# A change to a kernel

A Trainium2 kernel in Tile. Each change is traced through the code before it is run; then its result is given, and at the end why.

## The inputs

From the reference program:

~~~python
D_MODEL = 1024
BATCH = 1
SEQ = 256
DEPTH = 2
F32 = jnp.float32
CTX_LEN = 256
GRID_W = 64
N_EVEN = (DEPTH + 1) // 2
N_ODD = DEPTH // 2
N_MOD = 6
NORM_EPS = 1e-6
ML_HEADS = 4
ML_DH = 128
ML_W = ML_HEADS * ML_DH
ML_CHUNK = 64
AT_HEADS = 8
AT_KV = 2
AT_G = AT_HEADS // AT_KV
AT_DH = 64
AT_W = AT_HEADS * AT_DH
AT_KVW = AT_KV * AT_DH
Q_BLOCK = 128
ROPE_THETA = 10000.0
ROPE_NF = AT_DH // 4
EV_SPLITS = (ML_W, 2 * ML_W, 3 * ML_W, 4 * ML_W, 4 * ML_W + 4 * ML_HEADS,
             4 * ML_W + 4 * ML_HEADS + AT_W, 4 * ML_W + 4 * ML_HEADS + AT_W + AT_KVW)
EV_IN = 4 * ML_W + 4 * ML_HEADS + AT_W + 2 * AT_KVW
EV_MIX = ML_W + AT_W
S5_W = 512
S5_GSIZE = 16
S5_GROUPS = S5_W // S5_GSIZE
S5_N = 64
S5_CHUNK = 128
SSD_HEADS = 8
SSD_P = 64
SSD_W = SSD_HEADS * SSD_P
SSD_G = 2
SSD_N = 128
SSD_CONV = 3
SSD_CHUNK = 128
SSD_CONV_CH = SSD_W + 2 * SSD_G * SSD_N
OD_SPLITS = (S5_W, S5_W + SSD_W, S5_W + SSD_W + SSD_CONV_CH)
OD_MIX = S5_W + SSD_W
MOE_GROUPS = 4
~~~

The reference program's inputs, by name, type and shape:

~~~text
x: float32 [1, 256, 1024]
c: float32 [1, 1024]
ctx: float32 [1, 256, 1024]
c_ctx: float32 [1024]
ada_w: float32 [2, 1024, 6144]
ada_b: float32 [2, 6144]
norm_mix: float32 [2, 1024]
norm_ffn: float32 [2, 1024]
ev_w_in: float32 [1, 1024, 2832]
ev_w_out: float32 [1, 1024, 1024]
ml_gate_b: float32 [1, 16]
ml_norm: float32 [1, 512]
at_q_norm: float32 [1, 64]
at_k_norm: float32 [1, 64]
od_w_in: float32 [1, 1024, 2064]
od_w_out: float32 [1, 1024, 1024]
s5_a_re: float32 [1, 2, 32, 64]
s5_a_im: float32 [1, 2, 32, 64]
s5_log_dt: float32 [1, 2, 32]
s5_b_re: float32 [1, 2, 32, 64, 16]
s5_b_im: float32 [1, 2, 32, 64, 16]
s5_c_re: float32 [1, 2, 32, 16, 64]
s5_c_im: float32 [1, 2, 32, 16, 64]
s5_d: float32 [1, 512]
s5_glu_w: float32 [1, 512, 512]
s5_glu_b: float32 [1, 512]
ssd_conv_w: float32 [1, 3, 1024]
ssd_conv_b: float32 [1, 1024]
ssd_dt_bias: float32 [1, 2, 8]
ssd_a_log: float32 [1, 2, 8]
ssd_d: float32 [1, 8]
ssd_norm: float32 [1, 512]
moe_gr_w: float32 [2, 1024, 4]
moe_gr_b: float32 [2, 4]
moe_er_w: float32 [2, 1024, 16]
moe_er_b: float32 [2, 16]
moe_w_gate: float32 [2, 16, 1024, 512]
moe_w_up: float32 [2, 16, 1024, 512]
moe_w_down: float32 [2, 16, 512, 1024]
~~~

## The kernel

This version passes the check below. Parts that the changes do not touch are left out, as marked.

~~~python
import math
from itertools import chain, cycle
from contextlib import ExitStack, contextmanager
import concourse.bass as bass
import concourse.tile as tile
from concourse import mybir
from concourse._compat import with_exitstack
from concourse.bass import ds
F32 = mybir.dt.float32
F32R = mybir.dt.float32r
BF = mybir.dt.bfloat16
I32 = mybir.dt.int32
# ... lines 13 to 17 left out
DRAM = bass.MemoryType.DRAM
D = 1024
KD = 8
T = 512
# ... lines 22 to 24 left out
class Net:
    def __init__(self, ctx, tc, a):
        self.tc, self.nc, self.a = tc, tc.nc, a
        self.n, self.shsc, self.md, self.mcol, self.bgw, self.pools = 0, {}, {}, {}, iter(()), []
        ctx.enter_context(tc.manual_schedule(engines={mybir.EngineType.SP}))
        self.const = ctx.enter_context(tc.tile_pool(name="const", bufs=1))
        self.dr = ctx.enter_context(tc.tile_pool(name="dr", bufs=1, space=DRAM))
    @contextmanager
    def sub(self, name, **sb):
        with self.tc.tile_pool(name=name, bufs=1, reuse_waits="tile") as p:
            self.pools.append((p, sb))
            yield
            self.pools.pop()
    @contextmanager
    def phase(self, name, ps, **sb):
        with self.tc.tile_pool(name=name + "s", bufs=2, reuse_waits="tile") as self.sm, self.sub(name, **sb), \
                self.tc.tile_pool(name=name + "p", bufs=1, space=PSUM, reuse_waits="tile") as self.pp:
            self.npb = ps
            yield
    def nm(self, s):
        self.n += 1
        return f"{s}_{self.n}"
    def t(self, tag, shape, dt=F32):
        p, sb = next(x for x in reversed(self.pools) if tag in x[1])
        if isinstance(sb[tag], str):
            return self.t(sb[tag], shape, dt)
# ... lines 51 to 56 stand in the diff
        return self.pp.tile(list(shape), dt, name=self.nm("ps"), tag=tag, bufs=self.npb[tag])
    def split(self, hi, lo, src, eng=None):
        self.nc.scalar.copy(hi, src)
        (eng or self.nc.vector).tensor_sub(lo, src, hi.bitcast(F32))
    def mm3(self, p, x, y, first, last):
        mm = self.nc.tensor.matmul
        mm(p, x[0], y[0], start=first, stop=False)
        mm(p, x[0], y[1], start=False, stop=False)
        return mm(p, x[1], y[0], start=False, stop=last)
    def rsqrt(self, out, v, scale=1.0):
# ... lines 67 to 72 left out
        for it in range(3):
# ... lines 74 to 77 left out
            nc.vector.scalar_tensor_tensor(zn, t, 3.0, z, op0=ALU.subtract, op1=ALU.mult)
            z, f = zn, f * -2.0
        nc.vector.tensor_scalar(out, z, scale / f, None, op0=ALU.mult)
    def setup(self):
# ... lines 82 to 89 left out
        self.ident = c.tile([128, 128], F32, name="ident")
        nc.vector.tensor_scalar(self.ident, jp, 0.0, None, op0=ALU.is_equal)
# ... lines 92 to 94 left out
    def load_x(self):
        self.xs = [self.const.tile([128, 2, D], F32, name=self.nm("x"), tag="x", bufs=2) for _ in range(2)]
        return [self.nc.sync.dma_start(self.xs[g], self.a[nm][0].rearrange("(i p) f -> p i f", p=128))
                for g, nm in enumerate(("ctx", "x"))]
    def x(self, i):
        return self.xs[i // 2][:, i % 2, :]
    def ada_part(self, l, v):
# ... lines 102 to 104 left out
        for k in range(KD):
            for h in range(2):
                w = self.t("w", [128, D])
                nc.sync.dma_start(w, src[:, k, 2048 * v + D * h:2048 * v + D * h + D])
# ... lines 109 to 115 left out
                yield
        self.part = p
    def ada_a(self, l):
        nc = self.nc
        cols = self.sm.tile([128, 3, KD], F32, name=self.nm("acol"), tag="acol", bufs=1)
        for i in range(2):
            nc.sync.dma_start(cols[:, i, :], self.a["ada_b"][l, i * D:(i + 1) * D].rearrange("(p k) -> p k", k=KD))
        nc.sync.dma_start(cols[:, 2, :], self.a["norm_mix"][l].rearrange("(p k) -> p k", k=KD))
        nc.vector.tensor_scalar(cols[:, 1, :], cols[:, 1, :], 1.0, None, op0=ALU.add)
        yield from self.ada_part(l, 0)
# ... lines 126 to 129 left out
        for b in range(4):
# ... lines 131 to 134 left out
            nc.tensor.transpose(ptv[:, b, :], rows[:, b * 128:(b + 1) * 128], self.ident)
        sh = self.const.tile([128, 2, KD], F32, name=self.nm("sh"), tag="shc", bufs=2)
        sc = self.const.tile([128, 2, KD], F32, name=self.nm("sc"), tag="scc", bufs=2)
        v4 = pt.rearrange("q (b j r) -> q j b r", b=4, j=4)
        for o, j, c in ((sc, 2, 1), (sh, 0, 0)):
# ... lines 140 to 142 left out
            if c:
                nc.vector.tensor_mul(sc, sc, cols[:, 2, None, :].to_broadcast([128, 2, KD]))
        self.shsc[l] = sh, sc
    def ada_b(self, l):
        nc = self.nc
        self.mcol[l] = self.const.tile([128, 2, 2, KD], F32, name=self.nm("mcol"), tag="mcol", bufs=2)
        md = self.md[l] = self.dr.tile([2, 4096], F32, name=self.nm("mod"))
        for b in range(2):
            yield from self.ada_part(l, b + 1)
# ... lines 152 to 171 left out
    def bg(self, n=1000):
        for _ in range(n):
# ... lines 174 to 207 left out
                p = self.ps(tag=("ps", "a", "b")[kp % 3])
# ... lines 209 to 224 left out
    def h1T(self, out, xT, sh, sc, chunked=False):
# ... lines 226 to 245 left out
class Even(Net):
# ... lines 247 to 271 left out
    def in_w(self, src, c0, c1, eng=None, lo="wl"):
        src, n = src.rearrange("(p k) f -> p k f", k=KD), c1 - c0
        return self.split_w([(lambda w, k=k: [(w, src[:, k:k + 4, c0:c1])]) for k in (0, 4)], n, ("wh", lo), eng)
    def split_w(self, loads, n, tags, eng=None, hold=()):
# ... lines 276 to 290 left out
    def attn_prep(self, ax, i, qT, kT, va):
        nc = self.nc
        ss = self.sm.tile([128, 10], F32, name=self.nm("qss"), tag="qss")
        for c0, h0, h1 in ((16, 0, 8), (528, 8, 10)):
# ... lines 295 to 303 left out
        for j, (c0, nh) in enumerate(((16, 8), (528, 2))):
            src = ax[:, c0:c0 + 64 * nh]
            dst = self.t("s2", [128, 512])[:, :64 * nh]
# ... lines 307 to 407 left out
    def mlstm(self, cols, nM, qT, kT, v1, hh):
# ... lines 409 to 411 left out
        for h in range(ML_H):
            W = []
# ... lines 414 to 435 left out
            for sb in range(4):
# ... lines 437 to 439 left out
                for d in range(2):
                    w, offs, _ = W[d]
# ... lines 442 to 444 left out
            for tb in range(4):
                pn = self.ps([128, 2, 129], "b")
                for d in range(2):
                    w, _, where = W[d]
# ... lines 449 to 474 left out
    def even(self, hT, bg):
        nc, src = self.nc, self.a["ev_w_in"][0]
        bg = iter(bg)
# ... lines 478 to 500 left out
        self.yd = self.dr.tile([2 * T, D], F32, name="yd")
# ... lines 502 to 506 left out
        for j, dst in enumerate((qT, kT)):
# ... lines 508 to 542 left out
    def out_proj0(self, mix):
# ... lines 544 to 546 left out
        ws = []
# ... lines 548 to 570 left out
                p = self.ps([128, 256], ("ps", "a")[c4 % 2])
# ... lines 572 to 581 left out
    def layer0(self):
        with self.phase("E", dict(ps=2, a=2, b=2, o=1, d=1), wh=2, wl=2), self.sub("Eh", hT=4), \
# ... lines 584 to 592 left out
            xT = [self.t("m8", [128, 4, T]) for _ in range(2)]
# ... lines 594 to 613 left out
NE = 16
class Moe(Even):
# ... lines 616 to 621 left out
        self.slot = c.tile([128, 96], F32, name="slot")
        nc.gpsimd.iota(self.slot, pattern=[[1, 96]], base=1, channel_multiplier=0, allow_small_or_imprecise_dtypes=True)
# ... lines 624 to 668 left out
    def moe_norm(self, l, j, i, chunk, ss, last):
# ... lines 670 to 676 left out
        xT = self.t("s2", [128, 2, 128])
# ... lines 678 to 707 left out
    def route(self, lg, nt):
        nc, sm = self.nc, self.sm
        bc = lambda ap, *s: ap.to_broadcast(list(s))
# ... lines 711 to 724 left out
        w = self.const.tile([128, 2, nt], F32, name=self.nm("wj"), tag="wj", bufs=1)
# ... lines 726 to 731 left out
        self.OH = OH = []
        for oh in (oh1, oh2):
            o = sm.tile([128, nt, 16], F32, name=self.nm("OH"), tag="OH")
# ... lines 735 to 739 left out
        pr_ = self.ps([128, nt + 1, 16], "tr")
# ... lines 741 to 752 left out
    def ranks(self, nt, V=True):
        nc, sm = self.nc, self.sm
# ... lines 755 to 766 left out
    def slots(self, nt, C, rnd, tag=""):
        nc, sm = self.nc, self.sm
        p = self.ps([C, 32], "tr")
# ... lines 770 to 788 left out
    def expert_w(self, l, e, eng=None):
        nc, a = self.nc, self.a
        eng, self.lastD = iter(eng or [nc.sync] * 6), []
        gu = [[self.t("w", [128, 4, 512]) for _ in range(2)] for _ in range(2)]
        wd = [self.t("w", [128, 2, D]) for _ in range(2)]
        for h in range(2):
            for t, nm in zip(gu, ("moe_w_gate", "moe_w_up")):
                self.lastD.append(next(eng).dma_start(t[h], a[nm][l, ds(e, 1)].rearrange("o (p h k) f -> p (o h) k f", h=2, k=4)[:, h]))
        for h in range(2):
            self.lastD.append(next(eng).dma_start(wd[h], a["moe_w_down"][l, ds(e, 1)].rearrange("o (h p k) f -> (o h) p k f", h=2, k=2)[h]))
        return (lambda k: gu[0][k // 4][:, k % 4, :], lambda k: gu[1][k // 4][:, k % 4, :], lambda h, k: wd[h][:, k, :])
    def gather(self, gi, C):
        nc = self.nc
        xg = self.t("xg", [C, D])
        self.lastG = nc.gpsimd.indirect_dma_start(out=xg, out_offset=None, in_=self.h2d[:, :],
                                                  in_offset=bass.IndirectOffsetOnAxis(ap=gi, axis=0))
        xv = xg.rearrange("q (d b) -> q b d", b=KD)
        xT = self.t("xT", [128, KD, C])
        for q in range(2):
            p = self.ps([128, 4, C], "x")
            for k in range(4):
                nc.tensor.transpose(p[:, k, :], xv[:, 4 * q + k, :], self.ident[:C, :C])
            if q:
                nc.scalar.copy(xT[:, 4:8, :], p)
            else:
                nc.vector.tensor_copy(xT[:, 0:4, :], p)
        return xT
    def expert_up(self, xT, ws, C, tag="s2"):
        nc = self.nc
        wg, wu, _ = ws
        P = self.ps(tag="gu")
        Q = self.ps([128, 256], "gu") if C > 64 else None
        for k in range(KD):
            for j in range(4):
                self.up = nc.tensor.matmul(P[32 * j:32 * j + 32, :], xT[:, k, 32 * (j % 2):32 * (j % 2) + 32], (wg, wu)[j // 2](k),
                                           start=(k == 0), stop=(k == KD - 1))
            for j in range(4 if C > 64 else 0):
                nc.tensor.matmul(Q[32 * j:32 * j + 32, :], xT[:, k, 64:96], (wg, wu)[j // 2](k)[:, (j % 2) * 256:(j % 2) * 256 + 256],
                                 start=(k == 0), stop=(k == KD - 1))
        act = []
        for p, n in ((P, 512), (Q, 256))[:1 + (C > 64)]:
# ... lines 830 to 832 left out
            act.append(s)
        return act
    def expert_down(self, act, ws, si, C):
        nc, wd = self.nc, ws[2]
        tr = self.ps([128, 384], "tr")
        n1 = 384 if C > 64 else 256
        for n in range(4):
            h, kk = divmod(n, 2)
            nc.tensor.transpose(tr[:, n * 64:n * 64 + 64], act[0][:, h * 256 + kk:(h + 1) * 256:2], self.ident[0:64, 0:64])
        for kk in range(2 if C > 64 else 0):
            nc.tensor.transpose(tr[:, 256 + kk * 64:320 + kk * 64], act[1][:, kk::2], self.ident[0:64, 0:64])
        aT = self.t("aT", [128, 384])
        self.lastA = nc.vector.tensor_copy(aT[:, :n1], tr[:, :n1])
        O = self.ps(tag="o")
        O2 = self.ps([128, 256], "o") if C > 64 else None
        for n in range(4):
            h, kk = divmod(n, 2)
            for j in range(4):
                hf, b = divmod(j, 2)
                nc.tensor.matmul(O[32 * j:32 * j + 32, :], aT[:, n * 64 + 32 * b:n * 64 + 32 * b + 32], wd(h, kk)[:, hf * 512:hf * 512 + 512],
                                 start=(n == 0), stop=(n == 3))
            o = 256 + kk * 64 + 32 * h
            for c in range(4 if C > 64 else 0):
                nc.tensor.matmul(O2[32 * c:32 * c + 32, :], aT[:, o:o + 32], wd(h, kk)[:, c * 256:c * 256 + 256],
                                 start=(n == 0), stop=(n == 3))
        y = self.t("y2", [128, 512])
        nc.scalar.copy(y, O)
        self.scatter(y, si[0], 512)
        if C > 64:
            y = self.t("y1", [128, 256])
            nc.vector.tensor_copy(y, O2)
            self.scatter(y, si[1], 256)
    def scatter(self, y, idx, n):
        rows = self.yd.rearrange("t (c f) -> (t c) f", f=n)
# ... lines 867 to 870 left out
        self.scats.append(st)
    def overflow(self, l, tiles, C, ci, g=None):
        nc, nt = self.nc, len(tiles)
        rounds = range(1, -(-nt * 128 // C))
        R, nb = len(rounds), 1 + (C > 64)
        yd, cnt = self.yd, nc.values_load(ci[0:1, 0:1], min_val=0, max_val=nt * 128)
        with self.tc.If(cnt > C):
            self.to_dram(l, nt)
            gt = self.dr.tile([NE, R, C], I32, name=self.nm("gt"))
            st = self.dr.tile([NE, R, 128, nb], I32, name=self.nm("st"))
# ... lines 881 to 885 left out
            with self.tc.For_i(0, NE) as e:
                ws = self.expert_w(l, e)
                gi = self.sm.tile([C, R], I32, name=self.nm("ogi"), tag="ogi", bufs=1)
                nc.gpsimd.dma_start(gi, gt[ds(e, 1)].rearrange("o r c -> c (o r)"))
                si = self.sm.tile([128, R, nb], I32, name=self.nm("osi"), tag="osi", bufs=1)
                nc.gpsimd.dma_start(si, st[ds(e, 1)].rearrange("o r p b -> p (o r) b"))
                for r in range(R):
# ... lines 893 to 900 stand in the diff
        self.yd = self.dr.tile([2 * nt * 128, D], F32, name=self.nm("yd"))
        z = self.t("xg", [128, D])
        nc.gpsimd.memset(z, 0.0)
        if l:
            self.ranks(nt)
            self.h2d = self.dr.tile([nt * 128, D], F32, name=self.nm("h2d"))
        for j in range(nt):
            if l:
                nc.sync.dma_start(self.h2d[j * 128:(j + 1) * 128, :], self.hN[:, j, :])
            for k in range(2):
# ... lines 911 to 930 stand in the diff
            h, kk = divmod(n, 2)
            nc.tensor.transpose(tr[:, n * 64:n * 64 + 64], act[0][:, h * 256 + kk:(h + 1) * 256:2], self.ident[0:64, 0:64])
        for kk in range(2):
            nc.tensor.transpose(tr[:, 256 + kk * 64:320 + kk * 64], act[1][:, kk::2], self.ident[0:64, 0:64])
        aT = self.t("aT", [128, 4, C])
        nc.vector.tensor_copy(aT[:, :, 0:64], tr[:, 0:256].rearrange("p (n s) -> p n s", n=4))
        nc.vector.tensor_copy(aT[:, :, 64:96].rearrange("p (h k) s -> p h k s", h=2), tr[:, 256:384].rearrange("p (k h s) -> p h k s", k=2, h=2))
        y = self.t("w", [C, 2, D], F32R)
        y = [y[:, z, :] for z in range(2)]
        for hf in range(2):
# ... lines 941 to 950 stand in the diff
            self.wj, ci = self.route(self.lg, nt)
            self.ranks(nt)
            gi, si = self.slots(nt, C, 0)
            self.scats = []
            ws[1] = self.expert_w(l, 1, [nc.sync] * 3 + [nc.gpsimd] * 3)
            pre = self.lastD[3:]
            xT, gs = [], []
            for e in range(2):
                xT.append(self.gather(gi[:, e:e + 1], C))
                gs.append(self.lastG)
# ... lines 961 to 963 left out
            act = None
            for e in range(NE):
                if e + 2 < NE:
                    with self.tc.high_priority(offset=200):
                        xT.append(self.gather(gi[:, e + 2:e + 3], C))
                if e not in ws:
                    ws[e] = self.expert_w(l, e)
# ... lines 971 to 1009 stand in the diff
        self.ranks(nt, False)
        p = self.ps([128, 2, 16], "o")
        for j in range(2):
            for i in range(nt):
                o = sm.tile([128, 2, 64], F32, name=self.nm("oh"), tag="ohc")
                nc.vector.tensor_scalar(o, self.slot[:, None, 0:64].to_broadcast([128, 2, 64]), self.rank[j][:, i:i + 1], None, op0=ALU.is_equal)
                v = sm.tile([128, 2, 16], F32, name=self.nm("vc"), tag="vc")
                nc.vector.tensor_scalar(v[:, 0, :], self.OH[j][:, i, :], self.tok1[:, i:i + 1], None, op0=ALU.mult)
                nc.vector.tensor_scalar(v[:, 1, :], self.OH[j][:, i, :], w[:, j, i:i + 1], None, op0=ALU.mult)
                nc.tensor.matmul(p, o, v, start=(j == 0 and i == 0), stop=(j == 1 and i == nt - 1))
        sc = sm.tile([128, 2, 16], F32, name=self.nm("scol"), tag="scol", bufs=1)
        nc.vector.tensor_copy(sc, p)
        return sc
    def pick(self, e0, nt):
        nc = self.nc
        S = []
        for j in range(nt):
# ... lines 1027 to 1029 left out
            S.append(o.rearrange("p e s -> p (e s)"))
        xT = self.t("xT", [128, KD, 256])
        for kp in range(KD // 2):
# ... lines 1033 to 1038 left out
            o = xT[:, 2 * kp:2 * kp + 2, :]
# ... lines 1040 to 1043 left out
        return [xT[:, :, 64 * i:64 * i + 64] for i in range(4)]
    def expert_tr(self, act):
        nc = self.nc
        tr = self.ps([128, 256], "o")
        for n in range(4):
            h, kk = divmod(n, 2)
            self.after(nc.tensor.transpose(tr[:, n * 64:n * 64 + 64], act[0][:, h * 256 + kk:(h + 1) * 256:2], self.ident[0:64, 0:64]), self.up)
        aT = self.t("aT", [128, 256])
        nc.vector.tensor_copy(aT, tr)
        return aT
    def expert_out(self, aT, ws, e, sc):
        nc, wd = self.nc, ws[2]
        dst = self.t("D", [128, 256], F32R)
        nc.vector.tensor_scalar(dst, self.trow, sc[:, 0, e:e + 1], None, op0=ALU.is_equal)
        O = self.ps(tag="o")
        for n in range(4):
            h, kk = divmod(n, 2)
            for j in range(4):
                hf, b = divmod(j, 2)
                nc.tensor.matmul(O[32 * j:32 * j + 32, :], aT[:, n * 64 + 32 * b:n * 64 + 32 * b + 32], wd(h, kk)[:, hf * 512:hf * 512 + 512],
                                 start=(n == 0), stop=(n == 3))
        y = [self.t(t, [128, 512], F32R) for t in ("yh", "yl")]
        nc.scalar.activation(y[0], O, AF.Copy, scale=sc[:, 1, e:e + 1])
        nc.vector.scalar_tensor_tensor(y[1], O, sc[:, 1, e:e + 1], y[0].bitcast(F32), op0=ALU.mult, op1=ALU.subtract)
        return y, dst
    def expert_sum(self, r, acc, first, last):
        y, dst = r
        for j in range(len(acc)):
            for z in range(2):
                for hf in range(2):
                    h = slice(64 * hf, 64 * hf + 64)
                    self.nc.tensor.matmul(acc[j][hf], dst[h, j * 128:(j + 1) * 128], y[z][h, :], start=(first and z == 0), stop=(last and z == 1))
    def moe1(self, out):
        nc, nt, C = self.nc, 2, 64
        self.yd = None
        with self.phase("M1", dict(gu=2, x=1, o=1, acc=4, tr="o"), wb=2), self.sub("M1h", hs=2), self.sub("M1e", we=2), \
                self.sub("M1d", xT=2, S=2, s2=3, aT=2, yh=2, yl=2, D=2, tr=1, y2="yh", xg="w", cy="w"), self.sub("M1a", wa=8), \
                self.sub("M1c", wc=4, w=cycle(["wc"] * 4 + ["wa"] * 8 + ["wb"] * 2 + ["we"] * 2)):
            with self.tc.high_priority(offset=2000):
                ws = {0: self.expert_w(1, 0, [nc.gpsimd] * 4 + [nc.sync] * 2)}
            self.trow = self.t("tr", [128, 256])
# ... lines 1085 to 1087 left out
            self.hs = [self.t("hs", [128, nt, D], F32R) for _ in range(2)]
            for j in range(nt):
                for f in (slice(0, 512), slice(512, 1024)):
                    nc.scalar.copy(self.hs[0][:, j, f], self.hN[:, j, f])
                    nc.gpsimd.tensor_sub(self.hs[1][:, j, f], self.hN[:, j, f], self.hs[0][:, j, f].bitcast(F32))
            self.wj, ci = self.route(self.lg, nt)
            xT = self.pick(0, nt)
            sc = self.slot_cols(nt, self.wj)
            acc = [[self.ps(tag="acc") for _ in range(2)] for _ in range(nt)]
            act, res = None, []
            for e in range(NE + 2):
                if e < NE:
                    if e % 4 == 2 and e + 2 < NE:
                        xT += self.pick(e + 2, nt)
                    if e not in ws:
                        ws[e] = self.expert_w(1, e)
                    if e == NE - 1:
                        g = self.t("w", [128, D])
                        nc.sync.dma_start(g, self.md[1][1:2, 3 * D:4 * D].to_broadcast([128, D]))
                prev = act
                if e < NE - 1:
                    act = self.expert_up(xT[e], ws[e], C)
                if 0 < e <= NE:
                    aT = self.expert_tr(prev)
                if e > 1:
                    self.expert_sum(res.pop(0), acc, e == 2, e == NE + 1)
                if 0 < e <= NE:
                    res.append(self.expert_out(aT, ws[e - 1], e - 1, sc))
                if e == NE - 1:
                    act = self.expert_up(xT[e], ws[e], C)
            self.overflow(1, (2, 3), C, ci, {1: g})
            for j in range(nt):
                for hf in range(2):
                    f = slice(512 * hf, 512 * hf + 512)
                    t = self.t("s2", [128, 512])
                    nc.vector.tensor_mul(t, acc[j][hf], g[:, f])
                    x = self.x(2 + j)[:, f]
                    (nc.gpsimd if hf else nc.vector).tensor_add(x, x, t)
                nc.sync.dma_start(out[j * 128:(j + 1) * 128, :], self.x(2 + j))
SH = 8
# ... lines 1128 to 1134 stand in the diff
    def exp_acc(self, out, x):
        nc, sh = self.nc, list(x.shape)
        t = [self.sm_t(sh, f"ea{i}") for i in range(3)]
        ki = self.sm_t(sh, "eai", I32)
        nc.vector.tensor_scalar(t[0], x, -87.0, 87.0, op0=ALU.max, op1=ALU.min)
        nc.vector.tensor_scalar(t[1], t[0], 1.0 / math.log(2.0), 12582912.0, op0=ALU.mult, op1=ALU.add)
        nc.vector.tensor_scalar(t[1], t[1], 12582912.0, None, op0=ALU.subtract)
# ... lines 1142 to 1151 left out
    def log1p(self, out, e):
        nc, sh = self.nc, list(e.shape)
        z, z2, p = (self.sm_t(sh, f"lp{i}") for i in range(3))
# ... lines 1155 to 1162 left out
    def sincos(self, s, c, th):
        nc, sh = self.nc, list(th.shape)
        k, r, q = (self.sm_t(sh, f"sc{i}") for i in range(3))
        nc.vector.tensor_scalar(k, th, 1.0 / (2 * PI), 12582912.0, op0=ALU.mult, op1=ALU.add)
        nc.vector.tensor_scalar(k, k, 12582912.0, None, op0=ALU.subtract)
# ... lines 1168 to 1177 left out
    def cmul(self, o, a, b, t, eng=None):
        e, t = eng or (self.nc.vector,) * 2, (t * 2)[:2] if isinstance(t, list) else [t, t]
# ... lines 1180 to 1185 left out
    def odd_loads(self):
# ... lines 1187 to 1189 left out
        self.br = self.t("cy", [128, 2, 32, 16])
        for j, nm in enumerate(("s5_b_re", "s5_b_im")):
# ... lines 1192 to 1195 left out
        self.raw = self.t("raw", [32, 2, 128])
        for j, nm in enumerate(("s5_a_re", "s5_a_im")):
            for d in range(2):
                ld(self.raw[d * 16:(d + 1) * 16, j, :].rearrange("h (g n) -> h g n", g=2),
# ... lines 1200 to 1203 left out
    def s5_params(self):
        nc, raw, br, ld = self.nc, self.raw, self.br, self.ld
        p = self.ps([128, 2, 32], "tr")
        for j in range(2):
            nc.tensor.transpose(p[:, j, :], raw[:, j, :], self.ident[:32, :32])
# ... lines 1209 to 1216 left out
        self.pw = pw = self.t("pw", [128, 9, 2, 32])
        for r in range(2):
            self.after(nc.gpsimd.memset(pw[:, 0, r, :], 1.0 - r), self.gathered)
        nc.vector.tensor_mul(pw[:, 1, 0, :], mag, cs)
        nc.vector.tensor_mul(pw[:, 1, 1, :], mag, sn)
        t = self.sm_t([128, 4, 32], "s5t", bufs=1)
        for n in (1, 2, 4):
            b = [pw[:, n, None, r, :].to_broadcast([128, n, 32]) for r in range(2)]
            self.cmul([pw[:, n + 1:2 * n + 1, r, :] for r in range(2)], [pw[:, 1:n + 1, r, :] for r in range(2)], b,
# ... lines 1226 to 1233 left out
        nc.vector.tensor_scalar(am, pw[:, 1, 0, :], -1.0, None, op0=ALU.add)
        nc.vector.tensor_mul(u, am, A[:, 0, :])
        nc.vector.tensor_mul(mag, pw[:, 1, 1, :], A[:, 1, :])
        nc.vector.tensor_add(u, u, mag)
        nc.vector.tensor_mul(z[:, 0, :], u, w)
        nc.vector.tensor_mul(u, pw[:, 1, 1, :], A[:, 0, :])
# ... lines 1240 to 1242 left out
        bc = self.t("bc", [128, 2, 2, 32, 16])
        self.bf = bc.rearrange("p t r g c -> p (t r g c)")
        self.bb = bb = bc[:, 0]
        self.ct = bc[:, 1].rearrange("p r (d h) c -> p r d h c", d=2)
        tt = self.t("cy", [128, 32, 16])
        zb = [z[:, r, :, None].to_broadcast([128, 32, 16]) for r in range(2)]
        self.cmul([bb[:, 0], bb[:, 1]], zb, [br[:, 0], br[:, 1]], tt)
        self.lam = lam = self.t("lam", [128, 5, 2, 4, 16])
        sq = self.sm_t([128, 2, 2, 32], "s5sq", bufs=1)
        for l in range(5):
            if l == 0:
                q = pw[:, 8]
# ... lines 1255 to 1257 left out
            for f in range(2):
                for r in range(2):
                    nc.vector.tensor_scalar(lam[:, l, f, r::2, :], q[:, f].rearrange("p (d h) -> p d h", d=2), -1.0 if f and r else 1.0, None,
                                            op0=ALU.mult)
    def s5_v(self, d):
        V = [self.t("v", [128, 16, 8, 16]) for _ in range(2)]
        tmp = self.t("cy", [128, 16, 8, 16])
        pb = []
        for r in range(2):
            v = self.pw[:, 0:8, r, d * 16:(d + 1) * 16].rearrange("p e h -> p h e")
            if d == 0:
                v = v[:, :, ::-1]
            pb.append(v[:, :, :, None].to_broadcast([128, 16, 8, 16]))
        b = [self.bb[:, r, d * 16:(d + 1) * 16, None, :].to_broadcast([128, 16, 8, 16]) for r in range(2)]
        self.cmul(V, pb, b, tmp)
        return V
    def s5_min(self, V, tags):
        nc, mi = self.nc, []
# ... lines 1276 to 1287 stand in the diff
        t = self.t("ctr", [128, 2, 64])
        self.after(nc.gpsimd.dma_start(t, src[(q % 2) * 128:(q % 2) * 128 + 128]), self.gathered)
# ... lines 1290 to 1308 stand in the diff
        (dk, idq), sk = self.dk, self.t("sk", [128, 8, 16])
        nc.vector.tensor_mul(sk, dk[:, :, None].to_broadcast([128, 8, 16]), idq[:, None, :].to_broadcast([128, 8, 16]))
        for x in range(4):
            for gp in range(2):
                p = self.ps([128, 240], "ps")
                h = slice(gp * 64, gp * 64 + 64)
                def bb(r, d, gh):
                    o = ((r * 2 + d) * 16 + gh) * 16
                    return self.bf[h, o:o + 32]
                for q in range(4):
                    gh = 4 * x + q
                    o = p[32 * q:32 * q + 32]
                    for d in range(2):
                        for r in range(2):
                            c0 = self.ct[h, r, d, gh, :]
# ... lines 1324 to 1332 left out
                yield
        nc.gpsimd.tensor_add(E[:, :, 112:128], E[:, :, 112:128], sk)
        for q in range(4):
            nc.gpsimd.dma_start(self.ed[:, :, q, :], E[32 * q:32 * q + 16])
        tb.append(self.s5_skew())
        yield
    def s5_out(self, d, tag):
        ca = [self.t(tag, [128, 16, 8, 16]) for _ in range(2)]
        for r in range(2):
            self.nc.sync.dma_start(ca[r].rearrange("p h e c -> p (h e c)"), self.cad[2 * d + r])
        return ca
    def s5_skew(self):
        mt = [self.t(tag, [128, 4, 4, 128]) for tag in ("E", "LL")]
        for g in range(2):
            for s in range(8):
                self.nc.sync.dma_start(mt[g][16 * s:16 * s + 16], self.ed[:, 4 * g:4 * g + 4, :, (7 - s) * 16:(7 - s) * 16 + 128])
        return mt
    def od_w(self, c0):
        w = self.t("w", [128, KD, 128])
        self.nc.sync.dma_start(w, self.a["od_w_in"][0].rearrange("(p k) f -> p k f", k=KD)[:, :, c0:c0 + 128])
        hi, lo = (self.t(t, [128, KD, 128], F32R) for t in ("wh", "wl"))
        self.split(hi, lo, w, self.nc.gpsimd)
# ... lines 1355 to 1360 left out
    def u_w(self, hf):
        return self.in_w(self.a["od_w_in"][0], 256 * hf, 256 * hf + 256, self.nc.gpsimd, ("acsb", "wl")[hf])
    def s5_u(self, hT, w):
        nc = self.nc
        u2 = [self.t(tag, [64, 16, 8, 16]) for tag in ("xsT", "nz")]
        U = self.const.tile([128, 32, 64], F32, name="U", tag="x", bufs=2)
        for hf in range(2):
            w = w if hf == 0 else self.u_w(1)
            for sp in range(4):
                p = self.ps([128, 256])
                for k in range(KD):
                    self.mm3(p, self.hk(hT, k, slice(128 * sp, 128 * sp + 128)), [z[:, k, :] for z in w], k == 0, k == KD - 1)
                for j in range(2):
                    o = u2[hf][:, :, 2 * sp + j, :]
# ... lines 1375 to 1379 left out
            for q in range(2):
                p = self.ps([128, 8, 64], "b")
                for j in range(8):
                    nc.tensor.transpose(p[:, j, :], u2[hf][:, 8 * q + j].rearrange("p s c -> p (s c)"), self.ident[:64, :64])
                o = U[:, 16 * hf + 8 * q:16 * hf + 8 * q + 8, :]
                self.lastU = nc.scalar.copy(o, p) if q else nc.vector.tensor_copy(o, p)
        return U
    def s5_x(self, d, mi, U, xs):
        nc = self.nc
        for r in range(2):
            for q in range(2):
                p = self.ps([128, 8, 64], ("a", "b")[q])
                for j in range(8):
                    gh = 8 * q + j
                    for gp in range(2):
                        self.after(nc.tensor.matmul(p[gp * 64:gp * 64 + 64, j, :], mi[r][:, gh, gp * 64:gp * 64 + 64],
                                                    U[:, 16 * gp + gh, :], start=True, stop=True), self.lastU)
                o = xs[:, r, :, 8 * q:8 * q + 8].rearrange("p (e j) h -> p h e j", e=2)
                i = p.rearrange("p h (e j) -> p h e j", e=2)
                if d:
                    i = i[:, :, :, ::-1]
                if r:
                    nc.scalar.copy(o, i)
                else:
                    nc.vector.tensor_copy(o, i)
    def s5_scan(self, xs):
        nc, x = self.nc, xs.rearrange("p d r j h -> p (d r) j h")
        def step(l, a, b, n, tag):
            t = self.t(tag, [128, 2, 4, n, 16])
            for f in range(2) if n > 1 else (slice(0, 2),):
                i = a if n > 1 else a[:, None].to_broadcast([128, 2, 4, 1, 16])
                nc.vector.tensor_mul(t[:, f], i, self.lam[:, l, f, :, None, :].to_broadcast(list(i.shape)))
# ... lines 1412 to 1456 left out
        for hf in range(2):
# ... lines 1458 to 1467 left out
    def glu_w(self):
        nc, a = self.nc, self.a
        bc = self.sm_t([128, 4], "glub", bufs=1)
# ... lines 1471 to 1482 left out
        nc, (wp, bc) = self.nc, w
# ... lines 1484 to 1495 left out
        p = self.ps([128, 8, 4], "tr")
        for b in range(8):
            nc.tensor.transpose(p[:, b, :], cr[:, b * 128:(b + 1) * 128], self.ident[:4, :4])
        self.cw = self.t("cw", [128, 8, 4])
# ... lines 1500 to 1502 left out
        self.aneg = self.t("aneg", [128, 16])
# ... lines 1504 to 1529 left out
    def ssd_dt(self, hT, R):
# ... lines 1531 to 1533 left out
        wd = self.t("wh", [128, KD, 128], F32R)
# ... lines 1535 to 1541 left out
        dr = self.t("s2", [32, 512])
# ... lines 1543 to 1584 left out
    def ssd_L(self, R):
        nc, LL = self.nc, self.t("LL", [128, 2, 8, 128])
# ... lines 1587 to 1598 left out
    def ssd_in(self, hT, R):
        nc = self.nc
        xsT = self.t("xsT", [128, 4, T])
# ... lines 1602 to 1616 left out
        nz = self.t("nz", [128, 2, 1024])
# ... lines 1618 to 1636 left out
        for i in range(2):
            p = self.ps(tag="a")
            for b in range(4):
                nc.tensor.transpose(p[:, b * 128:(b + 1) * 128], zT[:, b, i * 128:(i + 1) * 128], self.ident)
            nc.scalar.copy(z[:, i, :], p)
    def ssd(self, R, mix):
        nc = self.nc
        xs, Bn, dt = R["xs"], R["B"], R["dt"]
        H = {}
        sts = self.t("xsT", [128, 2, 2, 512])
        for d in range(2):
            order = (0, 1, 2) if d == 0 else (1, 0, 3)
            st = sts[:, d]
            for n, i in enumerate(order):
                xw = self.t("s2", [128, 512])
                nc.vector.tensor_mul(xw.rearrange("p (h e) -> p h e", h=8), xs[:, i, :].rearrange("p (h e) -> p h e", h=8),
# ... lines 1653 to 1660 left out
                else:
                    q = st[:, 0, :]
                    t = self.t("s2", [128, 512])
# ... lines 1664 to 1667 left out
            yield
        ss = self.sm_t([128, 2], "sss", bufs=1)
        ys = []
        for i in range(2):
# ... lines 1672 to 1679 left out
            for h in range(SH):
                nc.tensor.matmul(py[:, h * 64:(h + 1) * 64], L[:, h, :], xs[:, 2 + i, h * 64:(h + 1) * 64], start=True, stop=True)
            y = self.t("s2", [128, 512])
            nc.gpsimd.tensor_mul(y.rearrange("p (h e) -> p h e", h=8), xs[:, 2 + i, :].rearrange("p (h e) -> p h e", h=8),
                                 self.sdk[:, :, None].to_broadcast([128, 8, 64]))
            nc.vector.tensor_add(y, y, py)
            ys.append(y)
            yield
        for i, y in enumerate(ys):
            for d in range(2):
# ... lines 1690 to 1693 left out
                t = self.t("s2", [128, 512])
# ... lines 1695 to 1697 left out
            yield
        for i, y in enumerate(ys):
            nc.vector.tensor_mul(y, y, R["z"][:, i, :])
            scr = self.t("s2", [128, 512])
# ... lines 1702 to 1705 left out
        for i, y in enumerate(ys):
            nc.vector.scalar_tensor_tensor(y, y, r[:, i:i + 1], self.sng, op0=ALU.mult, op1=ALU.mult)
            p = self.ps()
            for k in range(4):
                self.lastS = nc.tensor.transpose(p[:, k * 128:(k + 1) * 128], y[:, k * 128:(k + 1) * 128], self.ident)
            nc.scalar.copy(mix[:, :, i * 128:(i + 1) * 128], p.rearrange("p (k t) -> p k t", k=4))
            yield
    def odd_consts(self):
        nc = self.nc
        c = self.t("oc", [128, 5, 128])
        for j, (op, s) in enumerate(((ALU.is_ge, None), (ALU.is_le, None), (ALU.is_lt, NEG), (ALU.is_gt, NEG))):
# ... lines 1717 to 1722 left out
    def odd_tables(self):
        self.odd_loads()
        for _ in range(3):
            yield
        self.s5_params()
        yield
        for j in range(2):
            for q in range(4):
                self.s5_c(j, q)
                yield
        self.ssd_consts()
        yield
        self.sV = []
# ... lines 1736 to 1750 stand in the diff
                    w = self.u_w(0)
                    self.h1T(hT, xT, *self.shsc[1], True)
                    self.odd_consts()
# ... lines 1754 to 1765 stand in the diff
            with self.sub("OC", ca=2, wp=1, E=1, sk="s2"):
                tb.append(self.s5_out(1, "ca"))
                gw = self.glu_w()
                mix = self.t("acsb", [128, KD, 256])
                mix5, mixS = mix[:, 0:4], mix[:, 4:8]
                steps = dict(S=self.ssd(R, mixS), I=self.s5_intra(tb), Y=self.s5_y(U, xs, tb))
                for step in STEPS:
                    next(steps[step], None)
# ... lines 1774 to 1776 left out
    def out_w1(self):
        nc, wo = self.nc, self.a["od_w_out"][0]
        ws = []
        for c in range(4):
            w, f = self.t("v", [128, KD, 256]), slice(256 * c, 256 * c + 256)
# ... lines 1782 to 1784 left out
            ws.append(w)
        return ws
    def out_proj1(self, mix, ws):
        def mm(p, i, c4):
            for k in range(KD):
                o = self.nc.tensor.matmul(p, mix[k // 4][:, k % 4, i * 128 - 256:i * 128 - 128], ws[c4][:, k, :], start=(k == 0), stop=(k == KD - 1))
            return o
        self.out_proj(mm, 1, (2, 3), (self.lastY,))
@with_exitstack
def trunk_kernel(ctx: ExitStack, tc: tile.TileContext, a, out):
    net = Odd(ctx, tc, a)
# ... lines 1796 to 1802 stand in the diff
_INS = ["x", "c", "ctx", "c_ctx", "ada_w", "ada_b", "norm_mix", "norm_ffn",
        "ev_w_in", "ev_w_out", "ml_gate_b", "ml_norm", "at_q_norm", "at_k_norm",
        "od_w_in", "od_w_out", "s5_a_re", "s5_a_im", "s5_log_dt", "s5_b_re", "s5_b_im", "s5_c_re", "s5_c_im",
        "s5_d", "s5_glu_w", "s5_glu_b",
        "ssd_conv_w", "ssd_conv_b", "ssd_dt_bias", "ssd_a_log", "ssd_d", "ssd_norm",
        "moe_gr_w", "moe_gr_b", "moe_er_w", "moe_er_b", "moe_w_gate", "moe_w_up", "moe_w_down"]
def kernel(**inputs):
    import numpy as np
    import concourse.bacc as bacc
    from concourse.bass_utils import run_bass_kernel_spmd
# ... lines 1813 to 1818 left out
    out = nc.dram_tensor("out_0_dram", (1, 256, D), F32, kind="ExternalOutput").ap()
# ... lines 1820 to 1823 left out
~~~

## The check

Each version is built for the chip and then run in the instruction-level simulator with its race detector on. The run must end, and the outputs must be finite and agree with the reference within bounds. A version can fail by a data race, a semaphore race, a deadlock, NaN or inf, wrong values, a read of memory that it has not written, or a refusal by the build. The simulator fills memory that was never written with NaN and refuses most reads of bytes that still belong to an earlier tile. Tile gives a tile its slot at its first write; tiles of one tag take their slots in the order in which the code first writes them, while other ready work may be reordered; a deadlock over slots is found when the kernel is built. The race detector takes semaphore waits and drains, with what follows from them, as order. Queue order serves between TensorE's matmuls and transposes, except in the row-tile case below; on another engine it does not order a compute instruction's write after an earlier compute instruction's read, whatever the distance. It also counts as data races, when nothing orders them, two engines on one PSUM bank and 32-partition quadrant, reads included; two matmuls from different row tiles of one tiling mode into one bank and quadrant; and two Pool instructions in which different Q7 cores both read or both write the same 16 partitions, the cores being counted from each operand's start partition. A wait on an engine's compute instruction covers its earlier compute instructions. Most reads of SBUF or PSUM bytes last written under another tensor's name are refused, padding included.

## Change 1, to the kernel above

~~~diff
--- before.py
+++ after.py
@@ -51,6 +51,9 @@
         if not isinstance(sb[tag], int):
             return self.t(next(sb[tag]), shape, dt)
         return p.tile(list(shape), dt, name=self.nm(tag), tag=tag, bufs=sb[tag])
+    def skip(self, tag, n):
+        for _ in range(n):
+            self.t(tag, [128, 1])
     def ps(self, shape=(128, 512), tag="ps", dt=F32):
         if isinstance(self.npb[tag], str):
             tag = self.npb[tag]
@@ -893,8 +896,7 @@
                     xT = self.gather(gi[:, r:r + 1], C)
                     self.scats = []
                     self.expert_down(self.expert_up(xT, ws, C, "xg"), ws, [si[:, r, b:b + 1] for b in range(nb)], C)
-            g = g or self.gates(l, "cy")
-            self.combine(tiles, lambda j: [self.t("xg", [128, D]) for _ in range(2)], g)
+            self.combine(tiles, l, g)
         self.yd, self.scats = yd, []
     def to_dram(self, l, nt):
         nc = self.nc
@@ -911,20 +913,23 @@
                 nc.sync.dma_start(self.yd[j * 256 + 128 * k:j * 256 + 128 * k + 128, :], z)
     def last_rows(self, nt, C):
         nc, e = self.nc, NE - 1
+        w = self.sm.tile([128, 2, nt], F32, name=self.nm("wl"), tag="wl", bufs=1)
+        for j in range(2):
+            nc.vector.tensor_mul(w[:, j, :], self.wj[:, j, :], self.OH[j][:, :, e])
+        nc.vector.tensor_add(w[:, 0, :], w[:, 0, :], w[:, 1, :])
         S = self.t("s2", [128, 512])
-        p = self.ps([C, nt, 128], "tr")
+        p, pw = self.ps([C, nt, 128], "tr"), self.ps([C, 1], "x")
         for i in range(nt):
             o = S[:, i * 128:i * 128 + C]
             nc.vector.tensor_scalar(o, self.slot[:, :C], self.R1[:, i, e:e + 1], None, op0=ALU.is_equal)
             nc.tensor.transpose(p[:, i, :], o, self.ident)
+            nc.tensor.matmul(pw, o, w[:, 0, i:i + 1], start=(i == 0), stop=(i == nt - 1))
         dst = self.t("dst", [C, nt * 128], F32R)
         nc.scalar.copy(dst, p.rearrange("c i t -> c (i t)"))
-        w = self.sm.tile([128, 2, nt], F32, name=self.nm("wl"), tag="wl", bufs=1)
-        for j in range(2):
-            nc.vector.tensor_mul(w[:, j, :], self.wj[:, j, :], self.OH[j][:, :, e])
-        nc.vector.tensor_add(w[:, 0, :], w[:, 0, :], w[:, 1, :])
-        return dst, w[:, 0, :]
-    def last_down(self, act, wd, C):
+        sc = self.sm.tile([C, 1], F32, name=self.nm("wls"), tag="wls", bufs=1)
+        nc.vector.tensor_copy(sc, pw)
+        return dst, sc
+    def last_down(self, act, wd, C, sc):
         nc = self.nc
         tr = self.ps([128, 384], "tr")
         for n in range(4):
@@ -941,10 +946,11 @@
             O, f = self.ps([C, 512], "o"), slice(512 * hf, 512 * hf + 512)
             for n in range(4):
                 nc.tensor.matmul(O, aT[:, n, :], wd(*divmod(n, 2))[:, f], start=(n == 0), stop=(n == 3))
-            self.split(y[0][:, f], y[1][:, f], O)
+            nc.scalar.activation(y[0][:, f], O, AF.Copy, scale=sc)
+            nc.vector.scalar_tensor_tensor(y[1][:, f], O, sc, y[0][:, f].bitcast(F32), op0=ALU.mult, op1=ALU.subtract)
         return y
     def moe0(self):
-        with self.phase("M0", dict(x=1, gu=4, tr=1, o=2, ps="gu"), xg=3, xT=2, s2=4, aT=2, y2=2, y1=2, cy=2, raw=1, ctr=1, dst="raw"), \
+        with self.phase("M0", dict(x=1, gu=4, tr=1, o=2, ps="gu"), xg=3, xT=2, s2=4, aT=2, y2=2, y1=2, raw=1, ctr=1, dst="raw", cy=cycle(["LL", "xsT"])), \
                 self.sub("M0b", wb=5), self.sub("M0a", wa=5, w=chain(["wa"] * 5 + ["v"] * 4, cycle(["wb"] * 5 + ["wa"] * 5))):
             nc, nt, C, l, beside = self.nc, NT, 96, 0, self.odd_tables()
             ws = {0: self.expert_w(l, 0)}
@@ -971,39 +977,60 @@
                 if e:
                     self.expert_down(act, ws[e - 1], [si[:, b, e - 1:e] for b in range(2)], C)
                 act = self.expert_up(xT[e], ws[e], C)
-                if e == 12:
-                    dst, wl = self.last_rows(nt, C)
-                next(beside, None)
-            next(beside, None)
+                if e == 14:
+                    dst, sc = self.last_rows(nt, C)
+                for _ in range(3):
+                    next(beside, None)
+            for _ in beside:
+                pass
+            self.s5_cad()
             self.overflow(l, range(nt), C, ci)
             ys = [self.t("w", [128, 2, D]) for _ in range(6)]
             ys = ys[:2] + ys[4:]
-            g = self.gates(l, "w")
-            y = self.last_down(act, ws[NE - 1][2], C)
-            self.combine(range(nt), lambda j: [ys[j][:, k, :] for k in range(2)], g)
+            for j in range(nt):
+                self.load_y([ys[j][:, k] for k in range(2)], j)
+            g = self.t("w", [128, 2, D])
+            for r in range(2):
+                nc.sync.dma_start(g[:, r, :], self.gate(l, r))
+            W = [self.t("xg", [128, nt, 128]) for _ in range(2)]
+            for j in range(2):
+                nc.gpsimd.tensor_mul(W[j], self.ident[:, None, :].to_broadcast([128, nt, 128]), self.wj[:, j, :, None].to_broadcast([128, nt, 128]))
+            y15 = self.last_down(act, ws[NE - 1][2], C, sc)
+            h0, h1 = slice(0, 512), slice(512, 1024)
             for i in range(nt):
-                for hf in range(2):
-                    f, p = slice(512 * hf, 512 * hf + 512), self.ps(tag="gu")
+                y, w, r = ys[i], self.wj[:, :, i:i + 1], i // 2
+                x = self.x(i)
+                p = [self.ps(tag="gu") for _ in range(2)]
+                for hf, f in enumerate((h0, h1)):
                     for z in range(2):
-                        nc.tensor.matmul(p, dst[:, i * 128:(i + 1) * 128], y[z][:, f], start=(z == 0), stop=(z == 1))
-                    t = self.t("s2", [128, 512])
-                    nc.vector.scalar_tensor_tensor(t, p, wl[:, i:i + 1], g[i // 2][:, f], op0=ALU.mult, op1=ALU.mult)
-                    x = self.x(i)[:, f]
-                    (nc.gpsimd if hf else nc.vector).tensor_add(x, x, t)
-    def gates(self, l, tag):
-        g = self.t(tag, [128, 2, D])
-        for r in range(2):
-            self.nc.sync.dma_start(g[:, r, :], self.md[l][r:r + 1, 3 * D:4 * D].to_broadcast([128, D]))
-        return {r: g[:, r, :] for r in range(2)}
-    def combine(self, tiles, space, g):
+                        nc.tensor.matmul(p[hf], dst[:, i * 128:(i + 1) * 128], y15[z][:, f], start=(z == 0), stop=(z == 1 and hf == 1))
+                for k in range(2):
+                    nc.tensor.matmul(p[0], W[k][:, i, :], y[:, k, h0], start=False, stop=(k == 1))
+                nc.scalar.activation(y[:, 0, h1], y[:, 0, h1], AF.Copy, scale=w[:, 0])
+                nc.vector.scalar_tensor_tensor(y[:, 0, h1], y[:, 1, h1], w[:, 1], y[:, 0, h1], op0=ALU.mult, op1=ALU.add)
+                t = self.t("s2", [128, 512])
+                nc.vector.tensor_add(t, y[:, 0, h1], p[1])
+                nc.gpsimd.tensor_mul(t, t, g[:, r, h1])
+                nc.gpsimd.tensor_add(x[:, h1], x[:, h1], t)
+                t = self.t("s2", [128, 512])
+                nc.vector.tensor_mul(t, p[0], g[:, r, h0])
+                nc.vector.tensor_add(x[:, h0], x[:, h0], t)
+    def gate(self, l, r):
+        return self.md[l][r:r + 1, 3 * D:4 * D].to_broadcast([128, D])
+    def load_y(self, y, j):
+        for k in range(2):
+            self.nc.sync.dma_start(y[k], self.yd[j * 256:(j + 1) * 256, :].rearrange("(p j) f -> p j f", j=2)[:, k])
+    def combine(self, tiles, l, g=None):
         nc, w = self.nc, self.wj
         for j, i in enumerate(tiles):
-            y = space(j)
-            for k in range(2):
-                nc.sync.dma_start(y[k], self.yd[j * 256:(j + 1) * 256, :].rearrange("(p j) f -> p j f", j=2)[:, k])
+            y = [self.t("xg", [128, D]) for _ in range(2)]
+            self.load_y(y, j)
+            r = 0 if i < 2 else 1
             nc.scalar.activation(y[0], y[0], AF.Copy, scale=w[:, 0, j:j + 1])
             nc.vector.scalar_tensor_tensor(y[0], y[1], w[:, 1, j:j + 1], y[0], op0=ALU.mult, op1=ALU.add)
-            nc.gpsimd.tensor_mul(y[0], y[0], g[0 if i < 2 else 1])
+            if g is None:
+                nc.sync.dma_start(y[1], self.gate(l, r))
+            nc.gpsimd.tensor_mul(y[0], y[0], g[r] if g else y[1])
             nc.vector.tensor_add(self.x(i), self.x(i), y[0])
     def slot_cols(self, nt, w):
         nc, sm = self.nc, self.sm
@@ -1128,7 +1155,6 @@
 PI = math.pi
 SEGS = 32
 STEPS = "IISSIISISIIIIYSYSYSYYSYYYYY"
-S5_CA = ((0, 0, 0, ("v", "nz")), (0, 1, 1, ("xsT", "acsb")), (1, 0, 0, ("v", "nz")), (1, 1, 1, ("xsT", "acsb")))
 class Odd(Moe):
     def sm_t(self, shape, tag, dt=F32, bufs=1):
         return self.sm.tile(list(shape), dt, name=self.nm(tag), tag=tag, bufs=bufs)
@@ -1276,12 +1302,13 @@
         for r in range(2):
             m = self.t(tags[r], [128, 16, 128])
             for q in range(4):
-                p = self.ps(tag=("a", "b")[q % 2])
+                p = self.ps(tag="gu")
                 for j in range(4):
                     nc.tensor.transpose(p[:, j * 128:(j + 1) * 128], V[r][:, 4 * q + j].rearrange("p s c -> p (s c)"), self.ident)
                 nc.scalar.copy(m[:, 4 * q:4 * q + 4, :].rearrange("p h n -> p (h n)"), p)
+                yield
             mi.append(m)
-        return mi
+        self.mi.append(mi)
     def s5_c(self, j, q):
         nc, d = self.nc, q // 2
         src = self.a[("s5_c_re", "s5_c_im")[j]][0, d].rearrange("(g h) c n -> (h c) g n", g=2)
@@ -1290,19 +1317,24 @@
         p = self.ps([128, 128], "tr")
         nc.tensor.transpose(p, t.rearrange("p g n -> p (g n)"), self.ident)
         nc.scalar.mul(self.ct[:, j].rearrange("p d h c -> p (d h c)")[:, q * 128:(q + 1) * 128], p, (1.0, -1.0)[j])
-    def s5_ca(self):
-        sh = [128, 16, 8, 16]
-        self.cad = self.dr.tile([4, 128, 2048], F32, name="cad")
-        self.ed = self.dr.tile([16, 8, 4, 240], F32, name="ed")
-        for d, r, e, tags in S5_CA:
-            e = (self.nc.vector, self.nc.gpsimd)[e]
-            b = [self.pw[:, 1:9, r, d * 16:(d + 1) * 16].rearrange("p e h -> p h e")[:, :, :, None].to_broadcast(sh) for r in range(2)]
-            c = [self.ct[:, r, d, :, None, :].to_broadcast(sh) for r in range(2)]
-            ca, t = (self.t(tag, sh) for tag in tags)
-            e.tensor_mul(ca, c[r], b[0])
+    def s5_ca(self, d, r, tags, eng):
+        ca, t = self.t(tags[0], [128, 16, 8, 16]), None
+        n = len(eng)
+        for k, e in enumerate(eng):
+            h = slice(16 * k // n, 16 * (k + 1) // n)
+            sh = [128, 16 // n, 8, 16]
+            b = [self.pw[:, 1:9, j, d * 16:(d + 1) * 16].rearrange("p e h -> p h e")[:, h, :, None].to_broadcast(sh) for j in range(2)]
+            c = [self.ct[:, j, d, h, None, :].to_broadcast(sh) for j in range(2)]
+            t = self.t(tags[1], sh)
+            e.tensor_mul(ca[:, h], c[r], b[0])
             e.tensor_mul(t, c[1 - r], b[1])
-            (e.tensor_sub if r else e.tensor_add)(ca, ca, t)
-            self.nc.sync.dma_start(self.cad[2 * d + r], ca.rearrange("p h e c -> p (h e c)"))
+            (e.tensor_sub if r else e.tensor_add)(ca[:, h], ca[:, h], t)
+            yield
+        self.cas.append((self.cad[2 * d + r], ca.rearrange("p h e c -> p (h e c)")))
+    def s5_cad(self):
+        for o, i in self.cas:
+            self.nc.sync.dma_start(o, i)
+        self.cas = []
     def s5_intra(self, tb):
         nc, a = self.nc, self.a
         E = self.t("E", [128, 8, 240])
@@ -1736,15 +1768,26 @@
         for d in range(2):
             self.sV.append(self.s5_v(d))
             yield
+        self.mi = []
+        for d in range(2):
+            yield from self.s5_min(self.sV[d], ("v" if d else "LL", "v"))
+        self.cad = self.dr.tile([4, 128, 2048], F32, name="cad")
+        self.ed = self.dr.tile([16, 8, 4, 240], F32, name="ed")
+        self.cas = []
+        for r in range(2):
+            yield from self.s5_ca(0, r, (("v", "xsT")[r], "raw"), [self.nc.vector] * 4)
     def layer1(self):
         nc = self.nc
         with self.phase("O", dict(ps=3, a=2, b=2, o=1), s2=5, s4=2, nz=1, scr=1, acsb=1, m8="nz"), \
-                self.sub("O9", xs=1, oc=1, LL=1, xsT=1, sct=2):
+                self.sub("O9", xs=1, oc=1, sct=2):
             xT = self.t("xs", [128, KD, T])
             with self.sub("O0"):
-                mi = [self.s5_min(self.sV[0], ("LL", "v")), self.s5_min(self.sV[1], ("v", "v"))]
                 xT = [xT[:, 0:4], xT[:, 4:8]]
                 self.xnT(xT, True)
+                self.skip("v", 3)
+                for _ in chain(self.s5_ca(1, 0, ("v", "nz"), [nc.vector] * 2), self.s5_ca(1, 1, ("xsT", "nz"), [nc.gpsimd] * 2)):
+                    pass
+                self.s5_cad()
             with self.sub("OA", hT=4, w=2, zT="s4"):
                 with self.sub("O1", wh=2, wl=1):
                     hT = self.h1_tiles()
@@ -1754,12 +1797,12 @@
                     self.ssd_loads()
                     xs = self.t("xs", [128, 2, 2, 2 * SEGS, 16])
                     U = self.s5_u(hT, w)
+                    self.skip("v", 3)
                 with self.sub("O2", wh=3, wl=3):
                     R = {}
-                    self.s5_ca()
                     self.ssd_dt(hT, R)
                     for d in range(2):
-                        self.s5_x(d, mi[d], U, xs[:, d])
+                        self.s5_x(d, self.mi[d], U, xs[:, d])
                     self.s5_scan(xs)
                     self.ssd_in(hT, R)
                     tb = [self.s5_out(0, "v")]
@@ -1796,7 +1839,7 @@
     net.setup()
     net.moe_consts()
     net.layer0()
-    with net.sub("bg", bc=1, pw=1, lam=1, cw=1, aneg=1), net.sub("bv", v=4):
+    with net.sub("bg", bc=1, pw=1, lam=1, cw=1, aneg=1), net.sub("bv", v=4, LL=1, xsT=1):
         net.moe0()
         net.layer1()
     net.moe1(out[0])
~~~

### Trace

1. The diff, hunk by hunk.
   - `skip` makes tiles of a tag and never writes them.
   - `overflow` now calls `combine(tiles, l, g)`.
   - `last_rows` adds PSUM `pw` [96,1] on tag x, plus `wl` and `wls` in `sm`. `last_down` scales by `sc`.
   - `moe0`: tag cy becomes a cycle over LL and xsT. `last_rows` moves to e == 14 and three `next(beside)` run per expert. `s5_cad` is added. The tail uses diagonal tiles `W` (tag xg), `p[0]` and `p[1]` on gu, and `s2` temporaries.
   - `gate`, `load_y` and `combine` are rewritten.
   - `S5_CA` is removed. `s5_min` and `s5_ca` become generators; `s5_min` uses PSUM gu, and `s5_ca` uses v/xsT with raw or nz.
   - `odd_tables` adds the `s5_min` and `s5_ca(0, r)` work.
   - `layer1` drops LL and xsT from O9, adds skips, and runs `s5_ca(1, r)` in O0.
   - `bv` gains LL=1 and xsT=1.

2. `dst` is an alias of raw (bufs=1), and so is the `t` of `s5_ca(0, r, ..., "raw")`. Can such a `t` come after `dst`, which lives to the last matmul? Yields: 3, then 1 (params) = 4, 8 from `s5_c` = 12, 1 (ssd) = 13, 2 from `s5_v` = 15, 2 x 8 from `s5_min` = 31, 2 x 4 from `s5_ca` = 39. Experts 0 to 12 spend 39 `next` calls and the first one at e = 13 ends the generator. `dst` is created at e = 14, after all raw users. One expert earlier would still have worked, and the order holds without a cycle.

3. Tag v, four slots. The w chain places one v tile in expert 0 and three in expert 1, read by `expert_down` at e = 1 and e = 2. `s5_v` begins at about the 14th `next`, e = 4, so V0r, V0i, V1r, V1i take slots 0 to 3. `mi[0][1]` needs V0r, whose transposes ended in the r = 0 trip that fills LL. `mi[1][0]` takes V0i, `mi[1][1]` takes V1r after its r = 0 reads, and ca(0,0) takes V1i. Each freed tile has its last reader earlier in program order, and nothing reads `sV` later.

4. Tags LL and xsT. `br` takes LL and `tt` the other, so the two alive together in `s5_params` do not meet. The `s5_v` temporaries alternate, then LL takes `mi[0][0]` and xsT takes ca(0,1). Whether `ssd_consts` draws another cy is left out, but it would only swap the temporaries. Both stay in `bv`, which encloses `moe0` and `layer1`, so the data survives the phase change.

5. Does `skip("v", 3)` stall anything? It writes nothing, so by the slot rule it holds no slot. If slots follow an index, ca(0,0) is v tile 11 (slot 3), the skips are 12 to 14, and ca(1,0) is 15, slot 3 again, freed by the `s5_cad` store in `moe0`. After the second skip, the next v tiles are 19 and 20, slots 3 and 0. Slot 0 is `mi[0][1]`, last read by `s5_x(0)`, which is issued before. If any free slot serves, the freed ones are the same. The kernel already leaves two tiles of `ys` unwritten.

6. w tiles at the tail. Experts use 96, overflow 6, so `ys` starts at cycle position 93: 93 and 94 in wb, 95 and 96 dropped, 97 and 98 in wa. Expert 15's `wd` is 85 and 86 in wa. `g` is 99 and the tile of `last_down` is 100 (wb). wa then holds 85, 86, 97, 98, 99: five of five. No load waits for `last_down`'s release, although SP keeps program order.

7. `pw`: `matmul(pw, o, w[:, 0, i:i+1])` has K = 128, M = 96, N = 1, starts at i = 0 and stops at i = 3. Tag x is a bank of its own and the last gather (expert 15) was issued at e = 13. The transposes go to tr, so no `start` clears the bits of `pw`. `wl` is written before its first read, and `sc` is [96,1], matching `O`'s partitions. The slot weight is the weight of the one token in the slot, and zero for an empty slot. Since `dst` is one-hot, scaling before scattering equals the old scaling after it.

8. Tail group. For `p[0]`: z = 0 starts, z = 1 has stop False, then k = 0 and 1 add `W[k][:, i, :]` against `y[:, k, h0]`, with stop at k = 1. The Trainium skill (PSUM) says a matmul without the first flag adds where the written bit is set; both F32R matmuls set all 512 columns in 128 partitions. K is 96 then 128, both from row 0 over the whole array's width of row groups, so no second row tile appears. Operands pair F32R with F32R and F32 with F32. `p[1]` stops at z = 1 in its own gu bank. Half h1 gets `y0*w0 + y1*w1 + p[1]`, then the gate; h0 gets the same sum from the PE. Expert 15's round 0 was never scattered, so its `yd` rows are the memset zeros and nothing counts twice.

9. Engine legality. GpSimd touches `W`, `t`, `g` and `x`, all SBUF. VectorE has at most one PSUM tensor input per instruction, as the Trainium skill on PSUM requires. All start at partition 0, so Pool cores match. In-place `y[:, 0, h1]` moves from ScalarE to VectorE through tracked dependencies, and h0, read by the PE, is a different half.

10. `combine` with g None: the gate DMA overwrites `y[1]` after the VectorE read, a tracked write-after-read. SP order puts it before the next tile's loads, and three xg slots serve. In `moe1` g is `{1: g}` and tiles 2 and 3 give r = 1.

11. `s5_ca`: for n = 4 shapes are [128,4,8,16], and `ct[:, j, d, h, None, :]` and `pw[...][:, h, :, None]` broadcast to them. All quarters are written before the store. `cad` is created before `s5_cad`; rows 2 and 3 are stored in O0, before `s5_out(1, "ca")`. tag nz: `xnT` is left out, though its result goes to xs. ca(1,1) in xsT is stored before `s5_u` takes xsT.

12. `s5_min` draws one gu bank per trip beside two per expert, with four available and each copied out at once. `gathered` is not set in the printed loop; its setter is left out. Space: two 8 KiB cy buffers leave M0 and LL and xsT leave O9, both replaced by the same 16 KiB in `bv`.

13. Weighing: no step found a fault. The riskiest access is `dst` on raw, closed by `if e == 14` against 39 yields; next is v reuse in O0, closed by `self.s5_cad()` before `overflow`. Remaining doubt lies in left-out lines and slot scheduling. The forecast is a pass.

Verdict before the run: it passes the check (chance of passing: 77 in 100).

### Result

The version passed the check.

## Why change 1 passed

A near version deadlocked:

~~~text
DeadlockException: Deadlock detected!
Tile xsT_1500_8361 (needed by I-8363, InstTensorTensor from kernel.py::1329) is waiting for a slot of tag 'xsT' of pool 'bv' (bufs=1); all of that tag's slots are held by xsT_1170_6408.
Tile raw_1198_6590 (needed by I-6592, InstTensorTensor from kernel.py::1330) is waiting for a slot of tag 'raw' of pool 'M0' (bufs=1); all of that tag's slots are held by raw_1196_6586.
If the tiles on a line above must be live at the same time, raise bufs= for their tag or give some of them another tag.
  line 1863, in kernel: with tile.TileContext(nc) as tc:
~~~

From that version to this one:

~~~diff
--- before.py
+++ after.py
@@ -978,5 +978,5 @@
                     self.expert_down(act, ws[e - 1], [si[:, b, e - 1:e] for b in range(2)], C)
                 act = self.expert_up(xT[e], ws[e], C)
-                if e == 12:
+                if e == 14:
                     dst, sc = self.last_rows(nt, C)
                 for _ in range(3):
~~~

The tightest place is tag `raw`, with one slot. It serves both `dst` (`dst="raw"`) and every `t` of `s5_ca(0, r, ..., "raw")`. `dst` keeps the slot until the matmuls at the end of `moe0`.

`odd_tables` yields 3 + 1 + 8 + 1 + 2 + 16 + 8 = 39 times, and three `next` calls per expert use these up at e = 12. With `if e == 14:`, every raw temporary is traced and used before `dst` is written.

The near version had `if e == 12:`, after only 36 calls. Three quarters of ca(0,1) were then still to come. The message fits: raw_1196 is `dst`, since `nm` then gives 1197 to `wls` and 1198 to the next quarter's `t`, needed by I-6592 at `e.tensor_mul(t, c[1 - r], b[1])`. xsT_1170 is likely ca(0,1), unfinished, so xsT_1500, ca(1,1), cannot get its slot.

The cycle closes likely through SP's written order: the store in `s5_cad` needs the missing quarters and stands before the overflow block and the tail's loads, while `dst` is freed only in that tail. The deciding rule, that a slot passes on only when its holder is released, comes from the message; the count comes from the code.

On a chip. No chip run of this version is shown, and a pass in the simulator leaves that open.

The trace in hindsight. The forecast was right. Step 2 decided it: alias, 39 yields, `dst` at e = 14. Its remark that one expert earlier would work agrees with the count (39 calls are spent, and the next one only appends), but was not run. Step 3 is false in "read by `expert_down` at e = 1 and e = 2": expert 1's three v tiles are `gu` tiles, read by `expert_up` at e = 1; only expert 0's tile is a `wd`, read by `expert_down` at e = 1. The v slots are still free by e = 4. Step 1 is false in saying that `last_rows` adds `wl`: the old `last_rows` already made that tile, and the diff only moves it up; `wls` and `pw` are new. Steps 4, 11 and 12 leaned in part on left-out lines, and step 5 on two guesses about slots; the pass settles that no deadlock follows from the skips.

To carry over. When a generator is interleaved with a loop and a long-lived tile shares a one-slot tag with the generator's temporaries, count its yields against the `next` calls made before that tile's first write.
